# A change to a kernel

A Trainium2 kernel in Tile. Each change is traced through the code before it is run; then its result is given, and at the end why.

## The inputs

From the reference program:

~~~python
D_MODEL = 1024
BATCH = 1
SEQ = 256
DEPTH = 2
GRID_W = 64
CTX_LEN = 256
EPS = 1e-6
N_BRANCH = 3
M_HEADS = 4
M_DH = 128
M_WIDTH = M_HEADS * M_DH
M_CHUNK = 128
M_CONV = 3
M_FGATE_BIAS_LO = 3.0
M_FGATE_BIAS_HI = 6.0
A_HEADS = 8
A_NOPE = 64
A_ROPE = 32
A_VDIM = 64
A_QRANK = 384
A_KVRANK = 256
A_WIDTH = A_HEADS * A_VDIM
ATT_SCALE = (A_NOPE + A_ROPE) ** -0.5
Q_BLOCK = 128
ROPE_THETA = 10000.0
G_GROUPS = 4
G_CHUNK = 128
G_WIDTH = 512
G_DG = G_WIDTH // G_GROUPS
N_GROUPS = 4
EXP_PER_GROUP = 4
N_EXPERTS = N_GROUPS * EXP_PER_GROUP
TOP_K = 2
D_EXPERT = 512
IN_SPLIT = (M_WIDTH, M_WIDTH, M_WIDTH, M_WIDTH, 4 * M_HEADS, A_QRANK, A_KVRANK, A_ROPE,
            G_WIDTH, G_WIDTH, D_MODEL, D_MODEL, D_MODEL)
D_IN = sum(IN_SPLIT)
kernel_name = 'hybrid_mlstm_mla_gmlp_hmoe_diffusion_block'
~~~

The reference program's inputs, by name, type and shape:

~~~text
x: float32 [1, 256, 1024]
c: float32 [1, 1024]
ctx: float32 [1, 256, 1024]
c_ctx: float32 [1024]
w_ada: float32 [2, 1024, 6144]
b_ada: float32 [2, 6144]
norm1: float32 [2, 1024]
norm2: float32 [2, 1024]
final_norm: float32 [1024]
w_in: float32 [2, 1024, 6832]
m_conv: float32 [2, 3, 1024]
m_gate_b: float32 [2, 16]
m_norm: float32 [2, 512]
a_qnorm: float32 [2, 384]
a_wuq: float32 [2, 384, 768]
a_kvnorm: float32 [2, 256]
a_wukv: float32 [2, 256, 1024]
g_ws: float32 [2, 4, 128, 128]
g_bs: float32 [2, 4, 128]
g_vnorm: float32 [2, 512]
w_pa: float32 [2, 512, 1024]
w_pb: float32 [2, 512, 1024]
w_pc: float32 [2, 512, 1024]
w_out: float32 [2, 1024, 1024]
r_group: float32 [2, 1024, 4]
r_group_b: float32 [2, 4]
r_expert: float32 [2, 1024, 16]
r_expert_b: float32 [2, 16]
e_w1: float32 [2, 16, 1024, 512]
e_w3: float32 [2, 16, 1024, 512]
e_w2: float32 [2, 16, 512, 1024]
~~~

## The kernel

This version passes the check below. Parts that the changes do not touch are left out, as marked.

~~~python
from contextlib import ExitStack
import numpy as np
import concourse.bass as bass
import concourse.tile as tile
from concourse import mybir
from concourse.bass import ds
from concourse.masks import make_identity
from concourse._compat import with_exitstack
F32 = mybir.dt.float32
F32R = mybir.dt.float32r
BF16 = mybir.dt.bfloat16
I32 = mybir.dt.int32
# ... lines 13 to 17 left out
P = 128
D = 1024
KT = 8
TC = 256
# ... lines 22 to 29 left out
SEGS = ((0, 0, TC), (1, TC, T))
C_BADA, C_N1, C_N2, C_CONV, C_QN, C_KVN, C_MN, C_GVN, C_MGB, C_FN, NVEC = 0, 48, 56, 64, 88, 91, 93, 97, 101, 102, 110
O_MQ, O_MK, O_MV, O_MO, O_MG, O_AQ, O_AKV, O_AKR, O_GU, O_GV, O_BRA, O_BRB, O_BRC = (
    0, 512, 1024, 1536, 2048, 2064, 2448, 2704, 2736, 3248, 3760, 4784, 5808)
PRE0 = 19
HMIX = 3
POOL0 = (4,5,7,10)
GAT = (2, 1)
# ... lines 38 to 46 stand in the diff
PRE1 = 16
POST1 = 22
FIRST0 = ['b2']*4+['a']+['h']*4+['a']*2+['wa']*2+['w']*2+['h']*4+['b2']*4+['e2']*2+['t2']*4
RING0 = ['w']*2+['b2']*4+['wa']*2+['h']*8
# ... lines 51 to 61 stand in the diff
        return self.sb.tile(shape, dt, name=name or tag, tag=tag, bufs=TAGS[tag])
    def s(self, shape, dt, tag, name=None):
        return self.sp.tile(shape, dt, name=name or tag, tag=tag, bufs=SMALL.get(tag, 1))
    def mm(self):
        return self.pm.tile([P, 512], F32, name="mm", tag="mm")
    def bank(self, shape, name):
        return self.ps.tile(shape, F32, name=name, tag="sm")
def preload(g, after, func):
# ... lines 70 to 75 left out
ROWS = dict(a=4, b2=1, cz=1, t2=1, e2=1)
def unit_rows(tag):
    return ROWS.get(tag, 2)
def split_from(g, hi, lo, src, eng=None):
    g.nc.scalar.activation(hi, src, AF.Copy)
    (eng or g.nc.vector).tensor_tensor(lo, src, hi.bitcast(F32), op=ALU.subtract)
class Pipe:
    def __init__(self, g, tags, look, hl_tags):
        self.g, self.tags, self.look, self.hl_tags = g, tags, look, hl_tags
        self.units, self.items, self.raws, self.ready = [], [], {}, []
        self.single, self.half, self.loaded = False, None, 0
        self.pos = self.hl_i = self.pool = self.ahead = 0
    def add(self, key, parts, kt, nk, kind=""):
# ... lines 89 to 91 left out
        self.units.append((tag, [p[kt * P:(kt + nk) * P] for p in parts], nk))
        step = 2 if kind != "raw" else nk
        for o in range(0, nk, step):
            self.items.append((key, kt + o, min(step, nk - o), u, o, kind))
        return nk
    def add_matrix(self, key, parts, K, kind=""):
        kt = 0
        while kt < K:
            kt += self.add(key, parts, kt, K - kt, kind)
    def load(self, n):
        while self.loaded < min(n, len(self.units)):
            self.load_unit(self.loaded)
            self.loaded += 1
    def load_unit(self, u):
        g = self.g
        if u in self.raws:
            return
        tag, parts, nk = self.units[u]
        if tag == "x":
            o = 4 * (u % 2)
            raw = g.xT[:, o:o + 4, 0:TC].rearrange("p (r c) f -> p r c f", c=2)
            for c in range(2):
                g.nc.sync.dma_start(raw[:, 0:nk, c, :], parts[0][:, c * TC:(c + 1) * TC].rearrange("(k p) f -> p k f", p=P))
            self.raws[u] = (raw, 512)
            return
        if tag == "ah":
            if self.half is None:
                self.half = g.t([P, 2, 2, 512], F32, "a", "wraw")
                raw = self.half[:, 0]
            else:
                raw, self.half = self.half[:, 1], None
        else:
            raw = g.t([P, unit_rows(tag), 512], F32, tag, "wraw")
        off = 0
        for src in parts:
            w = src.shape[-1]
            g.nc.sync.dma_start(raw[:, 0:nk, off:off + w], src.rearrange("(k p) f -> p k f", p=P))
            off += w
        self.raws[u] = (raw, off)
    def fill(self, n):
        g = self.g
        while len(self.ready) < min(n, len(self.items)):
            _, _, nk, u, o, kind = self.items[len(self.ready)]
            self.load(u + 1 + self.ahead)
            raw, w = self.raws[u]
            if kind == "raw":
                self.ready.append(raw)
# ... lines 139 to 142 left out
            else:
                hi, lo = g.t([P, 2, 512], F32R, "wh", "whi"), g.t([P, 2, 512], F32R, "wl", "wlo")
            self.hl_i += 1
            if kind == "kv":
                for kk in range(nk):
                    split_from(g, hi[:, kk, :].rearrange("p (s h c) -> p h s c", s=2, c=64),
                               lo[:, kk, :].rearrange("p (s h c) -> p h s c", s=2, c=64),
                               raw[:, o + kk, :].rearrange("p (h s c) -> p h s c", s=2, c=64))
            else:
                eng = g.nc.gpsimd if self.pool and self.hl_i in self.pool else None
                n = 1 if self.single else nk
                for i in range(0, nk, n):
                    split_from(g, hi[:, i:i + n, 0:w], lo[:, i:i + n, 0:w], raw[:, o + i:o + i + n, 0:w], eng)
            self.ready.append((hi, lo))
# ... lines 157 to 166 left out
    def matrix(self, key, K):
        kt = 0
        while kt < K:
# ... lines 170 to 173 left out
            if self.g.ticking:
                tick(self.g)
# ... lines 176 to 178 left out
def fm_group(g, key, K, nch, rhs, ncols, evac):
    ps = [g.mm() for _ in range(nch)]
    for kt, nk, (hi, lo) in g.pipe.matrix(key, K):
# ... lines 182 to 188 left out
def tm_group(g, key, K, tiles, lhs, evac):
    ps = [g.mm() for _ in tiles]
    for kt, nk, (hi, lo) in g.pipe.matrix(key, K):
# ... lines 192 to 197 left out
def ada_load(g, l, col, w, k0, nk, tag):
    per = {"a": 8, "wa": 4, "h": 4}[tag] * 256 // w
    res = []
    for k in range(k0, k0 + nk, per):
        raw = g.t([P, per, w], F32, tag, "adw")
        g.nc.sync.dma_start(raw, g.w_ada[l][k * P:(k + per) * P, col:col + w].rearrange("(k p) f -> p k f", p=P))
        res += [raw[:, i, :] for i in range(per)]
    return res
class Ada:
    def __init__(self, g, l, pieces, w=512):
        self.g, self.l, self.pieces, self.w = g, l, pieces, w
        self.k = 0
    def left(self):
        return 2 * len(self.pieces) - self.k // 4
    def load(self, tag, ahead=0):
        k = self.k + 4 * ahead
        return ada_load(self.g, self.l, self.pieces[k // KT] * self.w, self.w, k % KT, 4, tag)
    def step(self, raws=None, hold=False):
        g = self.g
        nc, l, n, w = g.nc, self.l, len(self.pieces), self.w
        if raws is None:
            raws = self.load("wa")
        if self.k == 0:
            self.ps = g.bank([P, w], "adps")
        for raw in raws:
            j, k = self.k // KT, self.k % KT
            r = 32 * (k % 4)
            nc.tensor.matmul(self.ps[r:r + 32, :], g.sc62[:, k, 30 - 2 * j:62 - 2 * j], raw,
                             start=(j == 0 and k < 4), stop=(j == n - 1 and k >= 4))
            self.k += 1
        if not self.left() and not hold:
            self.finish()
    def finish(self):
        g = self.g
        nc, l, n, w = g.nc, self.l, len(self.pieces), self.w
        nch = w // P
        ev = g.t([P, 512], F32, "t2", "ev")[:, 0:w]
        nc.scalar.activation(ev, self.ps, AF.Copy)
        po = g.bank([P, nch, 32], "adpo")
        for c in range(nch):
            nc.tensor.matmul(po[:, c, 0:2 * n], ev[:, c * P:(c + 1) * P], g.lsel[:, 0:2 * n], start=True, stop=True)
        i = 0
        while i < n:
            m = i
            while m + 1 < n and self.pieces[m + 1] == self.pieces[m] + 1:
                m += 1
            a, b = nch * self.pieces[i], nch * (self.pieces[m] + 1)
            nc.vector.tensor_tensor(g.ada[l][:, a:b, :].rearrange("p (j c) s -> p c j s", c=nch),
                                    po[:, :, 2 * i:2 * m + 2].rearrange("p c (j s) -> p c j s", s=2),
# ... lines 247 to 259 stand in the diff
def norm_sums(g, xcols, width, dve_busy=False, ss=None):
    nc = g.nc
    n = len(xcols)
    ss = g.bank([P, 512], "ss") if ss is None else ss
    for i in range(n):
        sq = g.t([P, 512], F32, "t2", "sq")
        if i % 2 == 0 or dve_busy:
            nc.scalar.activation(sq[:, 0:width], xcols[i], AF.Square)
# ... lines 268 to 272 left out
def token_rstd(g, ss, ng, nt, dim, pt):
    nc = g.nc
    sp = g.t([P, 512], F32, "t2", "sp")
# ... lines 276 to 279 left out
    g.last = nc.scalar.activation(rs[:, 0:nt], pt[:, 0:nt], AF.Sqrt, scale=1.0 / dim, bias=g.eps)
    nc.vector.reciprocal(rs[:, 0:nt], rs[:, 0:nt])
    return rs
def norm_rstd(g, xcols, width, dim, ss=None, between=None):
# ... lines 284 to 290 left out
    for i in range(nt):
        nc.tensor.matmul(rr[:, i * P:(i + 1) * P], rs[:, i:i + 1].to_broadcast([P, P]), g.ident, start=True, stop=True)
    return rr
def modulation(g, l, which, A):
    nc = g.nc
    sh, sc, nv = (0, 8, C_N1) if which == 1 else (24, 32, C_N2)
    def scale(k, n):
        nc.vector.scalar_tensor_tensor(A[:, k:k + n, :], g.ada[l][:, sc + k:sc + k + n, :], 1.0,
                                       g.vec[l][:, nv + k:nv + k + n, None].to_broadcast([P, n, 2]), op0=ALU.add, op1=ALU.mult)
    return A, lambda k, s: g.ada[l][:, sh + k, s:s + 1], scale
def norm_mixer(g, l, between=None, then=None):
    nc = g.nc
    rr = norm_rstd(g, [g.xT[:, k, :] for k in range(KT)], T, D, g.ss, between)
# ... lines 304 to 306 left out
    A, B, scale = modulation(g, l, 1, g.s([P, KT, 2], F32, "A"))
    def chunk(k):
        if k % 2 == 0:
            scale(k, 2)
        u = g.t([P, 512], F32, "t2", "u")
        if l and k % HMIX:
            nc.vector.tensor_tensor(u, g.xT[:, k, :], rr, op=ALU.mult)
            for s, a, b in SEGS:
                nc.scalar.activation(u[:, a:b], u[:, a:b], AF.Identity, scale=A[:, k, s:s + 1], bias=B(k, s))
            split_from(g, g.h[k][:, 0, :], g.h[k][:, 1, :], u)
            return
        for s, a, b in SEGS:
            nc.vector.scalar_tensor_tensor(u[:, a:b], g.xT[:, k, a:b], A[:, k, s:s + 1], rr[:, a:b], op0=ALU.mult, op1=ALU.mult)
# ... lines 320 to 326 left out
def rotate(g, dst, src):
# ... lines 328 to 330 left out
    t2 = g.s([P, 256], F32, "rt")
    nc.vector.tensor_tensor(t2[R_LO, :], src[R_HI, :], g.rope[R_HI, 1, :], op=ALU.mult)
    nc.vector.tensor_tensor(dst, t1[R_LO, :], t2[R_LO, :], op=ALU.add)
def attention_proj(g, l):
    nc = g.nc
    w = g.w_in[l]
# ... lines 337 to 340 left out
    def ev1(c, ps):
        if c < 3:
            nc.scalar.activation(aqr[:, c, 0:wq], ps, AF.Copy)
# ... lines 344 to 348 left out
    fm_group(g, "akv", KT, 2, lambda k, c: h_cols(g, k, 0, T), [T, T],
             lambda c, ps: nc.scalar.activation(akr[:, c, :], ps, AF.Copy))
    def normed(raw, rr, n, width, col):
# ... lines 352 to 354 left out
        else:
            hi, lo = [g.t([P, n, width], F32R, "a", "nhl") for _ in range(2)]
        for c in range(n):
            u = g.t([P, 512], F32, "t2", "u")
            nc.vector.scalar_tensor_tensor(u[:, 0:width], raw[:, c, 0:width], g.vec[l][:, col + c:col + c + 1],
# ... lines 360 to 369 left out
    if l == 0:
        qt_ = [g.t([P, 4, 512], F32, "a", "qT") for _ in range(2)]
# ... lines 372 to 376 left out
    def uq(gi):
        def evq(c, ps):
            if c < 2:
                for i in range(2):
                    nc.scalar.activation(qT(gi * 4 + 2 * c + i)[0:64, 0:wq], ps[i * 64:(i + 1) * 64], AF.Copy)
                return
            for i in range(4 if lc else 0):
                nc.scalar.activation(qT(gi * 4 + i)[R_LO, 0:lc], ps[i * 32:(i + 1) * 32, 0:lc], AF.Copy)
            nc.vector.tensor_tensor(rs, ps[:, lc:wq], g.rope[:, 1, :], op=ALU.mult)
            nc.vector.tensor_tensor(rc, ps[:, lc:wq], g.rope[:, 0, :], op=ALU.mult)
        rs, rc = [g.s([P, 256], F32, "rt") for _ in range(2)]
# ... lines 388 to 396 left out
    kt_ = [g.t([P, 4, 512], F32, "a", "kT") for _ in range(2)]
    kT = lambda h: kt_[h // 4][:, h % 4, :]
    va = g.t([P, 4, 512], F32, "a", "va")
    def ukv(gi):
        _, _, (hi, lo) = g.pipe.next(("ukv", gi))
        psk = [g.mm() for _ in range(2)]
# ... lines 403 to 406 left out
        for c in range(2):
            for s in range(2):
                nc.scalar.activation(kt_[gi][0:64, c * 2 + s, :], psk[c][s * 64:(s + 1) * 64, :], AF.Copy)
# ... lines 410 to 417 left out
    for kt in kt_:
        nc.gpsimd.tensor_copy(kt[R_LO, :, :], g.gkr[R_LO, None, :].to_broadcast([32, 4, 512]))
# ... lines 420 to 429 left out
def attention(g, l, hp, qT, kT, va, yb):
# ... lines 431 to 433 left out
    for qt in range(q0, 4):
# ... lines 435 to 438 left out
        for h in (2 * hp, 2 * hp + 1):
# ... lines 440 to 442 left out
            nc.vector.tensor_reduce(mx, sc[:, 0:w], axis=AX.X, op=ALU.max)
            nm = g.s([P, 1], F32, "mx", "nm")
            nc.vector.tensor_scalar(nm, mx, -ASC, None, op0=ALU.mult)
            pr = g.t([P, 512], F32, "e1", "pr")
            rs = g.s([P, 1], F32, "ars")
            last = nc.scalar.activation(pr[:, 0:w], sc[:, 0:w], AF.Exp, scale=ASC, bias=nm, accum_out=rs)
# ... lines 449 to 466 left out
def mlstm_gates(g, l):
# ... lines 468 to 482 left out
    e2 = g.s([P, 4, 2, 4], F32, "ge", "ge2")
    nc.scalar.activation(e2, e, AF.Exp, scale=-1.0)
    e3 = g.s([P, 4, 2, 4], F32, "ge", "ge3")
    nc.scalar.activation(e3, e2, AF.Ln, bias=1.0)
# ... lines 487 to 557 left out
def conv_half(g, l, which):
# ... lines 559 to 562 left out
    def evac(c, ps):
        col = C_CONV + which * 4 + c
        wt = lambda tap: g.vec[l][:, col + 8 * tap:col + 8 * tap + 1]
        z = y[:, c, lo_t:T]
        nc.scalar.activation(z, ps, AF.Copy, scale=wt(1))
# ... lines 568 to 599 left out
def mlstm(g, l, gates, qc, kc, ktok, v1):
# ... lines 601 to 608 left out
    for j in range(4):
        for d in range(2):
# ... lines 611 to 613 left out
            if j < 3:
                kw = g.t([P, NH, 129], F32, "b2", "kw")
                nc.vector.tensor_tensor(kw, v1[:, t], ee[:, 2, j, d, :, None].to_broadcast([P, NH, 129]), op=ALU.mult)
                Cn = g.t([P, NH, 129], F32, "b2", "C")
                for hp in range(2):
                    pc = g.bank([P, 2, 129], "pc")
                    for h in (0, 1):
                        hh = hp * 2 + h
                        nc.tensor.matmul(pc[:, h, :], ktok[:, t, hh * P:(hh + 1) * P], kw[:, hh, :], start=True, stop=True)
                    if j == 0:
                        nc.scalar.activation(Cn[:, hp * 2:hp * 2 + 2, :], pc, AF.Copy)
                    else:
                        for h in (0, 1):
                            hh = hp * 2 + h
                            nc.vector.scalar_tensor_tensor(Cn[:, hh, :], Cst[d][:, hh, :], ee[:, 3, j, d, hh:hh + 1], pc[:, h, :], op0=ALU.mult, op1=ALU.add)
            if need_out:
                if t not in ST:
# ... lines 631 to 633 left out
                    ST[t] = g.t([P, NH, P], F32, "cz", "ST")
                    nc.scalar.activation(ST[t], ps, AF.Copy)
                pw = g.bank([P, NH, P], "pw")
                for h in range(NH):
                    r = d * 4 + h
                    nc.tensor.matmul(pw[:, h, :], g.identb, g.mask[d], start=True, stop=False)
                    nc.tensor.matmul(pw[:, h, :], g.lselb[0:96, r:r + 1].to_broadcast([96, P]), nM[:, j, :], start=False, stop=True)
                W = g.t([P, NH, P], F32, "e1", "W")
                for h in range(NH):
                    last = nc.scalar.activation(W[:, h, :], pw[:, h, :], AF.Exp, bias=a_[:, j, d, h:h + 1])
                PT = g.t([P, NH, P], F32, "e1", "PT")
                nc.vector.tensor_tensor(PT, ST[t], W, op=ALU.mult)
                nd = g.t([P, NH, 129], F32, "b2", "nd")
                for hp in range(2):
                    hsl = slice(hp * 2, hp * 2 + 2)
                    if j > 0:
# ... lines 650 to 652 left out
                        nc.vector.tensor_tensor(nd[:, hsl, :], pi, ee[:, 1, j, d, hsl, None].to_broadcast([P, 2, 129]), op=ALU.mult)
# ... lines 654 to 664 left out
                if t not in done:
                    nc.vector.tensor_tensor(hs[:, t], nd[:, :, 0:128], dn[:, :, None].to_broadcast([P, NH, P]), op=ALU.mult)
                    done.add(t)
                else:
                    hb = g.t([P, NH, P], F32, "e2", "hb")
                    nc.vector.tensor_tensor(hb, nd[:, :, 0:128], dn[:, :, None].to_broadcast([P, NH, P]), op=ALU.mult)
# ... lines 671 to 676 left out
def gate_proj(g, l):
    nc = g.nc
    w = g.w_in[l]
# ... lines 680 to 682 left out
    for off in (O_MO, O_GV):
        dst = g.t([P, 4, 512], F32, "a", "gp")
        tm_group(g, ("gp", off), KT, tiles, lambda k, t: h_cols(g, k, t * P, (t + 1) * P),
                 lambda t, ps, dst=dst: nc.scalar.activation(dst[:, t, :], ps, AF.Copy))
        res.append(dst)
    gu = g.t([P, 4, 512], F32, "a", "gu")
    fm_group(g, "gu", KT, 4, lambda k, c: h_cols(g, k, lo_t, T), [T - lo_t] * 4,
             lambda c, ps: nc.scalar.activation(gu[:, c, lo_t:T], ps, AF.Copy))
    return res[0], res[1], gu
def group_squares(g, ms, src, tiles, eng=None):
    nc = g.nc
    for t in tiles:
        sq = g.t([P, 4, P], F32, "t2", "sqg")
        v = src(t)
        (eng or nc.vector).tensor_tensor(sq, v, v, op=ALU.mult)
        nc.vector.tensor_reduce(ms[:, t, :], sq, axis=AX.X, op=ALU.add)
def gmlp(g, l, gv, gu, ms, after):
# ... lines 700 to 702 left out
    gws = g.t([P, 4, P], F32, "t2", "gws")
    nc.gpsimd.dma_start(gws, g.gws_d[l])
    gbs = g.t([P, 4, P], F32, "t2", "gbs")
    nc.gpsimd.dma_start(gbs, g.gbs_d[l:l + 1].to_broadcast([P, 4, P]))
# ... lines 707 to 712 left out
    with g.tc.issue_after(last.ins):
        last = nc.scalar.activation(sl, sl, AF.Sqrt, scale=1.0 / P, bias=g.eps)
    nc.vector.reciprocal(sl, sl)
    ms = ms[:, 0]
    def gated():
        yc = g.t([P, 4, 512], F32, "a", "yc")
        for t in tiles:
            v = grp(t)
            nc.vector.tensor_tensor(v, v, ms[:, t, :, None].to_broadcast([P, 4, P]), op=ALU.mult)
            ps = g.bank([P, 4, P], "pg")
            for c in range(4):
                nc.tensor.matmul(ps[:, c, :], v[:, c, :], gws[:, c, :], start=True, stop=True)
            y = g.t([P, 4, P], F32, "t2", "yg")
            ts_ = slice(t * P, (t + 1) * P)
            for c in range(4):
                nc.vector.scalar_tensor_tensor(y[:, c, :], ps[:, c, :], g.vec[l][:, C_GVN + c:C_GVN + c + 1], gbs[:, c, :], op0=ALU.mult, op1=ALU.add)
# ... lines 729 to 731 left out
def mlstm_out(g, l, hs, smo, ms, after):
# ... lines 733 to 737 left out
    for t in tiles:
        y = g.t([P, NH, P], F32, "t2", "ym")
        nc.vector.tensor_tensor(y, hs[:, t], ms[:, t, :, None].to_broadcast([P, NH, P]), op=ALU.mult)
        nc.vector.tensor_tensor(y, y, smo[:, t, :].rearrange("p (h c) -> p h c", c=P), op=ALU.mult)
        pt = g.bank([P, 4, P], "pt")
        for c in range(4):
            nc.tensor.transpose(pt[:, c, :], y[:, c, :], g.ident)
        for c in range(4):
            nc.scalar.activation(ya[:, c, t * P:(t + 1) * P], pt[:, c, :], AF.Copy, scale=g.vec[l][:, C_MN + c:C_MN + c + 1])
    return ya
def hi_lo(g, wd, name):
    if wd == T:
        return [g.t([P, 4, T], F32R, "a", name) for _ in range(2)]
    t = g.t([P, 2, 4, wd], F32R, "a", name)
    return t[:, 0], t[:, 1]
def branch(g, l, off, yx, y, mode, yHL=None, between=None):
# ... lines 754 to 759 left out
    for half in range(2):
        sg = [None] * 4
        def ev(c, ps, half=half):
            sg[c] = g.t([P, 512], F32, "b2", "sg")
# ... lines 764 to 770 left out
        def ev2(c, ps, half=half):
            dst = y[half][:, c, 0:wd]
            if mode == 0:
                nc.vector.tensor_tensor(dst, ps, sg[c][:, 0:wd], op=ALU.mult)
            else:
                t = g.t([P, 512], F32, "cz", "bt")
                nc.vector.tensor_tensor(t[:, 0:wd], ps, sg[c][:, 0:wd], op=ALU.mult)
                if mode == 1:
                    nc.vector.tensor_tensor(dst, dst, t[:, 0:wd], op=ALU.add)
                else:
                    nc.vector.tensor_tensor(t[:, 0:wd], dst, t[:, 0:wd], op=ALU.add)
# ... lines 782 to 785 left out
def mixer_seq(g, l):
    w = g.w_in[l]
    cols = lambda m, a, n=512: m[:, a:a + n]
    seq = [("aq", [cols(w, O_AQ, 384), g.w_gk[l]], KT, ""), ("akv", [cols(w, O_AKV, 256)], KT, "")]
# ... lines 790 to 792 left out
    for i in range(2):
        seq += [(("uq", i), [cols(g.w_uq2[l], i * 384, 384)], 3, ""), (("ukv", i), [cols(g.a_wukv[l], i * 512)], 2, "kv")]
# ... lines 795 to 797 left out
    seq += [(("gp", o), [cols(w, o)], KT, "") for o in (O_MO, O_GV)] + [("gu", [cols(w, O_GU)], KT, "")]
    for off, wp in ((O_BRB, g.w_pb), (O_BRC, g.w_pc), (O_BRA, g.w_pa)):
        for half in range(2):
            o = off + half * 512
            seq += [(("br", o), [cols(w, o)], KT, ""), (("pr", o), [cols(wp[l], half * 512)], 4, "")]
    seq += [(("out", i), [cols(g.w_out[l], i * 512)], KT, "") for i in range(2)]
    return seq
def mixer(g, l):
# ... lines 806 to 812 stand in the diff
        for i in range(4):
            for gi in (i, 4 + i):
# ... lines 815 to 830 stand in the diff
            b = Ada(g, 0, (i, 4 + i), 256)
            for gi in b.pieces:
                b.step(raws[gi], True)
            return b
        first = []
        chunk = norm_mixer(g, l, lambda: first.append(modulate(0)), lambda: first[0].finish())
        def pair(i):
            if i:
                modulate(i).finish()
            chunk(2 * i)
            chunk(2 * i + 1)
        pair(0)
        pair(1)
        g.first = [(lambda i=i: pair(i)) for i in range(2, 4)]
    else:
# ... lines 846 to 857 stand in the diff
    group_squares(g, ms[:, 1], lambda t: hs[:, t], out_tiles(l), nc.gpsimd)
    gated, last = gmlp(g, l, gv, gu, ms, last)
    wd = T if l == 0 else TC
    y = []
    def room():
        if l == 0:
            y.append(g.t([P, 4, T], F32, "a", "y"))
        elif not y:
# ... lines 866 to 874 left out
            ys[O_BRA] = mlstm_out(g, l, hs, smo, ms[:, 1], last)
    def early1(p):
        for u in EARLY1[p]:
            g.st.load_unit(u)
    if l:
        g.st = stream_pairs(g)
    branch(g, l, O_BRB, yb, y, 0, between=between)
    if l:
# ... lines 883 to 888 stand in the diff
    if l == 0:
        for k in range(0, KT, 2):
            nc.sync.dma_start(g.xT[:, k:k + 2, :], g.x_t[:, k:k + 2, :])
    branch(g, l, O_BRA, ys[O_BRA], y, 2, yHL)
    if l == 0:
        g.router = router_prep(g, l)
    else:
        early1(6)
    if l == 0:
        z = g.t([P, 512], F32, "cz", "zeros")
        nc.gpsimd.memset(z, 0.0)
        for i in range(4):
            nc.gpsimd.dma_start(g.fsum[i * P:(i + 1) * P, :].rearrange("p (q f) -> p q f", q=2), z[:, None, :].to_broadcast([P, 2, 512]))
    lo_t = 0 if l == 0 else TC
    wd = T - lo_t
    segs = [s for s in SEGS if s[1] >= lo_t]
    for half in range(2):
        def ev(c, ps, half=half):
            j = half * 4 + c
            for s, x0, x1 in segs:
                nc.vector.scalar_tensor_tensor(g.xT[:, j, x0:x1], ps[:, x0 - lo_t:x1 - lo_t], g.ada[l][:, 16 + j, s:s + 1],
                                               g.xT[:, j, x0:x1], op0=ALU.mult, op1=ALU.add)
        fm_group(g, ("out", half), KT, 4,
# ... lines 912 to 918 stand in the diff
    e = g.s([P, 4] + shape[2:], F32, tag)[:, 0:shape[1]]
    w4 = g.w4[:, None, :] if n == 1 else g.w4[:, None, None, :]
    nc.vector.tensor_tensor(e, v, vmax.to_broadcast(shape), op=ALU.is_equal)
    nc.vector.tensor_tensor(e, e, w4.to_broadcast(shape), op=ALU.mult)
    m = g.s([P, 4] + shape[2:-1] + [1], F32, tag + "m")[:, 0:shape[1]]
    nc.vector.tensor_reduce(m, e, axis=AX.X, op=ALU.max)
    nc.vector.tensor_tensor(o, e, m.to_broadcast(shape), op=ALU.is_equal)
def router_prep(g, l):
    nc = g.nc
    segs = SEGS if l == 0 else SEGS[1:]
    rw = g.t([P, KT, 32], F32, "b2", "rw")
    nc.gpsimd.dma_start(rw, g.rw_d[l])
    A, B, scale = modulation(g, l, 2, g.cp.tile([P, KT, 2], F32, name="A2", tag="A2"))
    scale(0, KT)
    rwa = g.t([P, 2, KT, 32], F32, "b2", "rwa")
    for s, _, _ in segs:
        nc.vector.tensor_tensor(rwa[:, s], rw, A[:, :, s:s + 1].to_broadcast([P, KT, 32]), op=ALU.mult)
    pB = g.bank([P, 2], "pB")
    for k in range(KT):
        q = 32 * (k % 4)
        nc.tensor.matmul(pB[q:q + 32, :], rw[:, k, :], g.ada[l][:, 24 + k, :], start=(k < 4), stop=(k >= 4))
# ... lines 940 to 942 left out
    for s in range(2):
        nc.tensor.matmul(pcB[:, s, :], evB[:, s:s + 1].to_broadcast([P, P]), g.lsel, start=True, stop=True)
    cb = g.cp.tile([P, 2, 32], F32, name="cb", tag="cb")
    nc.vector.tensor_tensor(cb, pcB, g.rb[l][:, None, :].to_broadcast([P, 2, 32]), op=ALU.add)
    diag = {}
    ns = len(segs)
    tiles = [g.t([P, 4, P], F32, tag, "diag") for tag in ("e1", "e1", "e2", "e2")[0:2 * ns]]
    for k in range(KT):
        for j, (s, _, _) in enumerate(segs):
            o = k * ns + j
            diag[k, s] = tiles[o // 4][:, o % 4, :]
            nc.gpsimd.tensor_scalar(diag[k, s], g.ident, A[:, k, s:s + 1], None, op0=ALU.mult)
    pb = g.bank([P, P], "pbr")
    nc.tensor.matmul(pb[0:16, :], g.ada[l][:, 24:32, :].rearrange("p a b -> p (a b)"), g.ident, start=True, stop=True)
    br = g.s([16, P], F32, "r8", "br")
    nc.scalar.activation(br, pb[0:16, :], AF.Copy)
    nc.gpsimd.dma_start(g.brd[l], br)
    if l == 0:
        rows = g.t([P, 2, D], F32, "a", "shift")
        rows = {s: [rows[:, s, q * 512:(q + 1) * 512] for q in range(2)] for s in range(2)}
    else:
        rows = {1: [g.t([P, 512], F32, "e2", "shift") for _ in range(2)]}
    for s in rows:
        for q in range(2):
            nc.gpsimd.dma_start(rows[s][q].rearrange("p (k f) -> p k f", f=P),
                                g.brd[l].rearrange("(k s) f -> s k f", s=2)[s:s + 1, q * 4:q * 4 + 4, :].to_broadcast([P, 4, P]))
    return rwa, cb, diag, rows
def route(g, l):
# ... lines 971 to 976 left out
    if l == 0:
        r.xg = [g.t([P, 2, D], F32, "a", "xg") for _ in range(2)]
        for t in r.xg:
            nc.gpsimd.memset(t, 0.0)
    rwa, cb, diag, rows = g.router
# ... lines 982 to 984 left out
    def turned(q):
        res = []
        for i in range(nt):
# ... lines 988 to 991 left out
            res.append(pt.rearrange("p c f -> p (c f)"))
# ... lines 993 to 998 left out
    rs = token_rstd(g, ss, 4, nt, D, g.mm())
# ... lines 1000 to 1002 left out
    le = g.t([P, 512], F32, "t2", "le")
    nc.scalar.activation(le[:, 0:Tm], pl[:, 0:Tm], AF.Copy)
# ... lines 1005 to 1013 left out
    for q in range(2):
        f = slice(q * 512, (q + 1) * 512)
        for i in range(nt):
            h = r.tok[:, i, f] if l else g.t([P, 512], F32, "b2", "htok")
            if WHO[l][q * nt + i] == "1":
                nc.scalar.activation(h, pts[i], AF.Copy, scale=rs[:, i:i + 1])
                nc.gpsimd.tensor_tensor(h, h, rows[seg(i)][q], op=ALU.add)
            else:
                nc.vector.scalar_tensor_tensor(h, pts[i], rs[:, i:i + 1], rows[seg(i)][q], op0=ALU.mult, op1=ALU.add)
# ... lines 1023 to 1031 left out
    sm4 = lambda name, *d: g.s([P, 4] + list(d), F32, name)[:, 0:nt]
    v1 = sm4("v1m", 4, 1)
    nc.vector.tensor_reduce(v1, el, axis=AX.X, op=ALU.max)
    gm = sm4("gm", 1)
    nc.vector.tensor_reduce(gm, gl, axis=AX.X, op=ALU.max)
# ... lines 1037 to 1040 left out
    e2 = sm4("e2r", 4, 4)
    nc.vector.scalar_tensor_tensor(e2, o[0], -3.0e38, el, op0=ALU.mult, op1=ALU.add)
    v2 = sm4("v2m", 4, 1)
    nc.vector.tensor_reduce(v2, e2, axis=AX.X, op=ALU.max)
    first_argmax(g, o[1], e2, v2, s44, "eq")
    r.Ek = Ek = sm("Ek", [P, 2, 4, 4, 4])
    for k in range(2):
        nc.vector.tensor_tensor(Ek[:, k, 0:nt], o[k], sel[:, :, :, None].to_broadcast(s44), op=ALU.mult)
# ... lines 1049 to 1061 left out
    def weights():
# ... lines 1063 to 1065 left out
        nc.vector.tensor_reduce(mc, rk[:, nt, :], axis=AX.X, op=ALU.max)
# ... lines 1067 to 1069 left out
        nc.vector.tensor_tensor(gd[:, :, 0:4], gl, gm.to_broadcast(s4), op=ALU.subtract)
# ... lines 1071 to 1073 left out
        nc.vector.tensor_reduce(gd[:, :, 4:5], d, axis=AX.X, op=ALU.add)
# ... lines 1075 to 1077 left out
        nc.vector.tensor_reduce(gs, ge[:, :, 0:4], axis=AX.X, op=ALU.add)
# ... lines 1079 to 1086 left out
        for k, dst in ((0, r.wE), (1, w2)):
            nc.vector.tensor_tensor(dst, Ek[:, k, 0:nt].rearrange("p t a b -> p t (a b)"), pw[:, :, k:k + 1].to_broadcast([P, nt, 16]), op=ALU.mult)
# ... lines 1089 to 1091 left out
def overflow_tokens(g, r, i, x):
    nc = g.nc
    for q in range(2):
# ... lines 1095 to 1100 left out
        for c in range(4):
            nc.tensor.transpose(pt[:, c, :], row[:, c * P:(c + 1) * P], g.ident)
        nc.scalar.activation(x[q], pt, AF.Copy)
def overflow_expert(g, l, x, e, put):
    nc = g.nc
    def product(ps, lhs, wsrc, K, cols):
        for k in range(K):
            raw = g.s([P, 512], F32, "ow")
# ... lines 1109 to 1123 left out
        py = g.mm()
        product(py, lambda k: gt[:, k, :], g.e_w2, 4, slice(q * 512, (q + 1) * 512))
        put(q, py)
def overflow(g, l, r, cap, put_tile):
    nc = g.nc
    nt = r.nt
    wt = g.s([P, 4, 16], F32, "ovw")
# ... lines 1131 to 1145 left out
def moe_rows(g, r, st, cap=P):
# ... lines 1147 to 1261 left out
    for e in range(NE):
# ... lines 1263 to 1285 left out
        if e == OVER0:
            cnt = nc.values_load(r.mci[0:1, 0:1], min_val=0, max_val=T)
            with g.tc.If(cnt > cap):
                def put(i, acc):
                    for q in range(2):
                        rows = g.fsum[i * P:(i + 1) * P, q * 512:(q + 1) * 512]
# ... lines 1292 to 1315 left out
def moe_chip(g, r, st, cap=64):
# ... lines 1317 to 1322 left out
    def prep(gi):
        oh = g.t([P, 2, 2, P], F32, "e1", "oh2")
# ... lines 1325 to 1330 left out
        x = g.t([P, KT, P], F32, "wh", "x1")
        for q in range(2):
# ... lines 1333 to 1337 left out
            if q == 0:
                nc.scalar.activation(x[:, 0:4, :], pt, AF.Copy)
# ... lines 1340 to 1342 left out
    def weights(oh):
        pc = g.bank([P, 2, P], "pcw")
        for i in range(nt):
            nc.tensor.transpose(pc[:, i, :], oh[:, 1, i, :], g.ident)
        sw = g.s([P, 1], F32, "sw1")
        nc.vector.tensor_reduce(sw, pc.rearrange("p a b -> p (a b)"), axis=AX.X, op=ALU.max)
        C = g.t([P, 2 * P], F32R, "e2", "C")
        nc.vector.tensor_scalar(C, pc.rearrange("p a b -> p (a b)"), 0.0, None, op0=ALU.is_gt)
# ... lines 1351 to 1353 left out
    def second(gi, G, sw, C):
# ... lines 1355 to 1358 left out
        for c in range(4):
            nc.tensor.transpose(pt[:, c, :], G[:, c * P:(c + 1) * P], g.ident)
        gt = g.t([P, 4, P], F32, "b2", "gt")
        nc.scalar.activation(gt, pt, AF.Copy)
        yh = g.t([P, D], F32R, "wl", "yh")
        yl = [None if whole(gi, q) else g.t([P, 512], F32R, "cz", "yl") for q in range(2)]
        for q in range(2):
            py = g.bank([P, 512], "py")
            for kt, nk, raws in paired(st, ("y", gi, q), 4):
                for kk in range(nk):
                    k = kt + kk
                    for s in range(2):
                        hs = slice(s * cap, (s + 1) * cap)
                        nc.tensor.matmul(py[hs, :], gt[:, k, hs], raws[s][:, kk, :], start=(k == 0), stop=(k == 3))
            f = slice(q * 512, (q + 1) * 512)
            if whole(gi, q):
                yw = g.t([P, 512], F32, "cz", "yw")
                nc.scalar.activation(yw, py, AF.Copy, scale=sw)
                continue
            nc.scalar.activation(yh[:, f], py, AF.Copy, scale=sw)
            nc.vector.scalar_tensor_tensor(yl[q], py, sw, yh[:, f].bitcast(F32), op0=ALU.mult, op1=ALU.subtract)
        for q in range(4):
# ... lines 1381 to 1391 left out
            for c in range(2):
                k = q * 2 + c
                to_x(k, pf[:, c, :])
                sq = g.t([P, 512], F32, "t2", "sq")
# ... lines 1396 to 1398 left out
    def to_x(k, f):
        x = g.xT[:, k, TC:T]
        nc.vector.scalar_tensor_tensor(x, f, g.ada[1][:, 40 + k, 1:2], x, op0=ALU.mult, op1=ALU.add)
# ... lines 1402 to 1405 left out
    for gi in range(n):
        x, oh = xs.pop(gi)
        ph = [g.mm() for _ in range(2)]
        for w in range(2):
# ... lines 1410 to 1413 left out
            for kt, nk, raws in paired(st, ("h", gi, w), KT):
                for kk in range(nk):
                    k = kt + kk
                    for s in range(2):
                        hs = slice(s * cap, (s + 1) * cap)
                        nc.tensor.matmul(ph[w][hs, :], x[:, k, hs], raws[s][:, kk, :], start=(k == 0), stop=(k == KT - 1))
        G = g.t([P, 512], F32, "b2", "G")
# ... lines 1421 to 1424 left out
        if gi == 1:
            cnt = nc.values_load(r.mci[0:1, 0:1], min_val=0, max_val=T)
            with g.tc.If(cnt > cap):
                def put(i, acc):
                    for q in range(2):
                        pt = g.bank([P, 4, P], "pt")
                        for c in range(4):
                            nc.tensor.transpose(pt[:, c, :], acc[q][:, c * P:(c + 1) * P], g.ident)
# ... lines 1433 to 1438 left out
    ss = [g.mm()[:, 0:1] for _ in range(nt)]
    second(*pend)
    return ss
def paired(st, key, K):
    kt = 0
    while kt < K:
# ... lines 1445 to 1449 left out
def stream_rows(g):
    n0 = len(FIRST0)
    st = Pipe(g, lambda i: FIRST0[i] if i < n0 else RING0[(i - n0) % len(RING0)], 3, ["w", "a"])
# ... lines 1453 to 1456 left out
    for e in range(NE):
        at = [0, 0]
        while min(at) < KT:
# ... lines 1460 to 1465 left out
def stream_pairs(g):
    n0 = len(FIRST1)
    st = Pipe(g, lambda i: FIRST1[i // 2] if i < 2 * n0 else RING1[(i // 2 - n0) % len(RING1)], 0, [])
    st.ahead = 8
    def add(key, srcs, K, most=4):
        kt = 0
        while kt < K:
            for s in range(2):
                nk = st.add(key + (s,), [srcs[s]], kt, min(most, K - kt), "raw")
            kt += nk
    def ys(gi):
        for q in range(2):
            last = gi == NE // 2 - 1 and q == 1
            add(("y", gi, q), [w2_view(g, 1, 2 * gi + s, q) for s in range(2)], 4, 1 if last else 4)
    for gi in range(NE // 2):
        for w, src in enumerate((g.e_w1, g.e_w3)):
            add(("h", gi, w), [src[1, 2 * gi + s] for s in range(2)], KT)
        if gi:
            ys(gi - 1)
# ... lines 1485 to 1496 stand in the diff
    g.gws_d, g.gbs_d, g.rw_d = gws, gbs, rw
    g.cp = cp = ctx.enter_context(tc.tile_pool(name="cp", bufs=1))
    g.sb = ctx.enter_context(tc.tile_pool(name="sb", bufs=1))
    g.pm = ctx.enter_context(tc.tile_pool(name="pm", bufs=4, space=PSUM))
    g.ps = ctx.enter_context(tc.tile_pool(name="ps", bufs=4, space=PSUM))
    dp = ctx.enter_context(tc.tile_pool(name="dp", bufs=1, space=DRAM))
    g.ticking = False
    g.first = []
    g.ss = None
    def const(name, shape, src=None, dt=F32, eng=None):
        t = cp.tile(shape, dt, name=name, tag=name)
        if src is not None:
# ... lines 1509 to 1515 stand in the diff
        nc.sync.dma_start(g.xT[:, k:k + 4, :], x_t[:, k:k + 4, :])
    preload(g, nc.scalar.activation(g.sc62[:, :, 30:32], cs, AF.Silu), AF.Sqrt)
    g.vec = [const("vec0", [P, NVEC], vecs[0])]
    g.lsel = const("lsel", [P, 32], lsel)
    g.ident = const("ident", [P, P])
    make_identity(nc, g.ident)
    g.ones = const("ones", [P, P])
    nc.gpsimd.memset(g.ones, 1.0)
    g.eps = const("eps", [P, 1])
    nc.gpsimd.memset(g.eps, EPS)
    g.triF = const("triF", [P, P])
    nc.gpsimd.affine_select(g.triF, g.ones, [[1, P]], ALU.is_ge, 0.0, base=0, channel_multiplier=-1)
    g.triB = const("triB", [P, P])
    nc.gpsimd.affine_select(g.triB, g.ones, [[-1, P]], ALU.is_ge, 0.0, base=0, channel_multiplier=1)
    g.anti = const("anti", [P, P])
    nc.gpsimd.affine_select(g.anti, g.ones, [[1, P]], ALU.is_equal, 0.0, base=-(P - 1), channel_multiplier=1)
    g.identb = const("identb", [P, P], dt=BF16)
    nc.vector.tensor_copy(g.identb, g.ident)
    g.onesb = const("onesb", [P, P], dt=BF16)
    nc.vector.tensor_copy(g.onesb, g.ones)
    slt = g.t([P, 512], F32, "t2", "sltf")[:, 0:P]
    nc.vector.tensor_tensor(slt, g.triF, g.ident, op=ALU.subtract)
    g.slt = const("slt", [P, P], dt=BF16)
    nc.vector.tensor_copy(g.slt, slt)
    io = g.t([P, 512], F32, "t2", "iotaf")[:, 0:P]
    nc.gpsimd.iota(io, [[1, P]], base=1, channel_multiplier=0, allow_small_or_imprecise_dtypes=True)
    g.iota = const("iota", [P, P], dt=BF16)
    nc.vector.tensor_copy(g.iota, io)
    g.w4 = const("w4", [P, 4])
    nc.gpsimd.iota(g.w4, [[-1, 4]], base=4, channel_multiplier=0, allow_small_or_imprecise_dtypes=True)
    g.mask = [const(f"mask{d}", [P, P], dt=BF16) for d in range(2)]
    for m, tri in zip(g.mask, (g.triF, g.triB)):
        nc.vector.tensor_scalar(m, tri, -1.0, 1.0e30, op0=ALU.add, op1=ALU.mult)
    io = const("tokens", [P, 4])
    nc.gpsimd.iota(io, [[P, 4]], base=-256, channel_multiplier=1, allow_small_or_imprecise_dtypes=True)
    g.pln = const("pln", [P, 4, 2], dt=BF16)
    nc.vector.memset(g.pln[:, :, 1:2], -BIG)
    nc.vector.tensor_copy(g.pln[:, :, 0:1], io[:, :, None])
    g.lselb = const("lselb", [P, 32], dt=BF16)
    nc.gpsimd.tensor_copy(g.lselb, g.lsel)
    g.rb = [const(f"rb{l}", [P, 32], rb[l:l + 1, :].to_broadcast([P, 32]), eng=nc.gpsimd) for l in range(2)]
    g.rope = const("rope", [P, 2, 256], rope, eng=nc.gpsimd)
    g.swap = const("swap", [P, P], swap, eng=nc.gpsimd)
    g.vec.append(const("vec1", [P, NVEC], vecs[1], eng=nc.gpsimd))
    g.ada = [const(f"ada{l}", [P, 48, 2]) for l in range(2)]
# ... lines 1561 to 1567 stand in the diff
    for u in sorted(range(PRE0), key=lambda u: FIRST0[u] in ("w", "wa")):
        st.load_unit(u)
    st.load(PRE0)
    with tc.tile_pool(name="moe0", bufs=1) as g.sp:
# ... lines 1572 to 1578 stand in the diff
    g.tok = g.t([P, 2, D], F32, "a", "ht")
    st.load(PRE1)
    with tc.tile_pool(name="moe1", bufs=1) as g.sp:
        r = route(g, 1)
        r.weights()
        st.load(POST1)
        ss = moe_chip(g, r, st)
        rr = g.bank([P, TC], "rr")
        for i, s in enumerate(ss):
            rs = g.s([P, 1], F32, "frs")
            nc.scalar.activation(rs, s, AF.Sqrt, scale=1.0 / D, bias=g.eps)
            nc.vector.reciprocal(rs, rs)
            nc.tensor.matmul(rr[:, i * P:(i + 1) * P], rs.to_broadcast([P, P]), g.ident, start=True, stop=True)
        o = g.t([P, KT, 256], F32, "a", "o")
        for k in range(KT):
            nc.vector.scalar_tensor_tensor(o[:, k, :], g.xT[:, k, TC:T], g.vec[1][:, C_FN + k:C_FN + k + 1], rr, op0=ALU.mult, op1=ALU.mult)
            if k % 2:
                nc.sync.dma_start(out[:, k - 1:k + 1, :], o[:, k - 1:k + 1, :])
def host_layout(inputs):
    f = lambda n: np.asarray(inputs[n])
    A = {}
    xa = np.concatenate([f('ctx')[0], f('x')[0]], axis=0)
    A['x_t'] = xa.T.reshape(KT, P, T).transpose(1, 0, 2)
    A['c_t'] = np.stack([f('c_ctx'), f('c')[0]], axis=-1).reshape(KT, P, 2).transpose(1, 0, 2)
    vecs = np.zeros((2, NVEC, P), np.float32)
    col = lambda a: a.reshape(2, -1, P)
    vecs[:, C_BADA:C_N1] = col(f('b_ada'))
    vecs[:, C_N1:C_N2] = col(f('norm1'))
    vecs[:, C_N2:C_CONV] = col(f('norm2'))
    vecs[:, C_CONV:C_QN] = col(f('m_conv'))
    vecs[:, C_QN:C_KVN] = col(f('a_qnorm'))
    vecs[:, C_KVN:C_MN] = col(f('a_kvnorm'))
    vecs[:, C_MN:C_GVN] = col(f('m_norm'))
    vecs[:, C_GVN:C_MGB] = col(f('g_vnorm'))
# ... lines 1613 to 1619 stand in the diff
    gk[:, :, 0:16] = w_in[:, :, O_MG:O_MG + 16]
    kr = w_in[:, :, O_AKR:O_AKR + 32]
    gk[:, :, 64:96] = kr
    gk[:, :, 96:112] = kr[:, :, 16:32]
    gk[:, :, 112:128] = kr[:, :, 0:16]
    A['w_gk'] = gk
    uq = f('a_wuq').reshape(2, 384, AH, 96)
    uq = uq.reshape(2, 384, 2, 4, 96)
    A['w_uq2'] = np.concatenate([uq[..., 0:64].reshape(2, 384, 2, 256), uq[..., 64:96].reshape(2, 384, 2, 128)], axis=-1).reshape(2, 384, 768)
    A['a_wukv'] = f('a_wukv')
    A['gws'] = f('g_ws').transpose(0, 3, 1, 2)
    A['gbs'] = f('g_bs')
    for n in ('w_pa', 'w_pb', 'w_pc', 'w_out'):
        A[n] = f(n)
    r = np.zeros((2, D, 32), np.float32)
    r[:, :, 0:4] = f('r_group')
    r[:, :, 4:20] = f('r_expert')
    A['rw'] = r.reshape(2, KT, P, 32).transpose(0, 2, 1, 3)
    rb = np.zeros((2, 32), np.float32)
    rb[:, 0:4] = f('r_group_b')
    rb[:, 4:20] = f('r_expert_b')
    A['rb'] = rb
    for n in ('e_w1', 'e_w3', 'e_w2'):
        A[n] = f(n)
    half = 16
    rows = 256 // 64
    rr = np.repeat(np.arange(rows, dtype=np.float32), 64)
    cc = np.tile(np.arange(64, dtype=np.float32), rows)
    inv = (np.float32(10000.0) ** (-np.arange(0, half, 2, dtype=np.float32) / np.float32(half))).astype(np.float32)
    ang = np.concatenate([rr[:, None] * inv, cc[:, None] * inv], axis=-1).astype(np.float32)
    co, si = np.cos(ang).T.astype(np.float32), np.sin(ang).T.astype(np.float32)
    rope = np.zeros((P, 2, 256), np.float32)
# ... lines 1652 to 1656 left out
    A['rope'] = rope
    pr = np.arange(P)
    A['lsel'] = (pr[:, None] % 32 == np.arange(32)[None, :]).astype(np.float32)
    A['swap'] = -(pr[:, None] == (pr ^ 16)[None, :]).astype(np.float32)
    return {k: np.ascontiguousarray(v) for k, v in A.items()}
_OUT = (P, KT, 256)
def from_chip(o):
    return np.ascontiguousarray(np.asarray(o).transpose(2, 1, 0)).reshape(1, 256, D)
# ... lines 1665 to 1671 stand in the diff
        args.append(nc.dram_tensor(f"in_{name}", a.shape, mybir.dt.from_np(a.dtype), kind="ExternalInput").ap())
    args.append(nc.dram_tensor("out_0", _OUT, F32, kind="ExternalOutput").ap())
    with tile.TileContext(nc) as tc:
        block_kernel(tc, *args)
    r = _run(nc, [arrays], core_ids=[0])
    return from_chip(r.results[0]["out_0"])
~~~

## The check

Each version is built for the chip and then run in the instruction-level simulator with its race detector on. The run must end, and the outputs must be finite and agree with the reference within bounds. A version can fail by a data race, a semaphore race, a deadlock, NaN or inf, wrong values, a read of memory that it has not written, or a refusal by the build. The simulator fills memory that was never written with NaN and refuses most reads of bytes that still belong to an earlier tile. Tile gives a tile its slot at its first write; tiles of one tag take their slots in the order in which the code first writes them, while other ready work may be reordered; a deadlock over slots is found when the kernel is built. The race detector takes semaphore waits and drains, with what follows from them, as order. Queue order serves between TensorE's matmuls and transposes, except in the row-tile case below; on another engine it does not order a compute instruction's write after an earlier compute instruction's read, whatever the distance. It also counts as data races, when nothing orders them, two engines on one PSUM bank and 32-partition quadrant, reads included; two matmuls from different row tiles of one tiling mode into one bank and quadrant; and two Pool instructions in which different Q7 cores both read or both write the same 16 partitions, the cores being counted from each operand's start partition. A wait on an engine's compute instruction covers its earlier compute instructions. Most reads of SBUF or PSUM bytes last written under another tensor's name are refused, padding included.

## Change 1, to the kernel above

~~~diff
--- before.py
+++ after.py
@@ -38,9 +38,6 @@
 OUT = (3, 4)
 AHEAD0 = 8
 LATE = 2
-LATER = 8
-TAIL = 5
-START1 = 8
 WHO0 = "00010011"
 WHO1 = "00100000"
 POST0 = 19
@@ -51,11 +48,10 @@
 FIRST1 = ["x"]+["h","h","h","h","w","wa","a","a","a","ah"]+["t2"]*2
 RING1 = ["h","h","h","h","w","wa","a","a","a","ah"]
 TURN = 8
-START0 = 18
 OVER0 = 4
 EARLY1 = ((0, 1), (14, 15), (16, 17), (), (), (), ())
 WHO = ("01010101", "0101")
-TAGS = dict(a=9, w=2, wa=2, wh=2, wl=2, h=8, t2=4, e1=2, e2=2, cz=2, b2=6)
+TAGS = dict(ad=2, a=9, w=2, wa=2, wh=2, wl=2, h=8, t2=4, e1=2, e2=2, cz=2, b2=6)
 SMALL = dict(r8=2, rt=2, gkr=1, mx=4, ars=4, ge=2, dn=2, oh=9, A=2, eq=2, eqm=2, tb=2, sw1=2, frs=2)
 class Ctx:
     def t(self, shape, dt, tag, name=None):
@@ -247,13 +243,36 @@
                                     g.vec[l][:, C_BADA + a:C_BADA + b].rearrange("p (j c) -> p c j", c=nch)[:, :, :, None].to_broadcast([P, nch, m + 1 - i, 2]),
                                     op=ALU.add)
             i = m + 1
+class Rows:
+    def __init__(self, g, chunks):
+        self.g, self.chunks = g, list(chunks)
+        self.raws, self.k = [], 0
+    def left(self):
+        return len(self.chunks) - self.k
+    def load(self, n):
+        g = self.g
+        while len(self.raws) < min(n, len(self.chunks)):
+            l, j, _ = self.chunks[len(self.raws)]
+            raw = g.t([P, D], F32, "ad", "adw")
+            r = (j - 16 if l == 0 else 32 + j) * P
+            g.nc.sync.dma_start(raw, g.w_adt[r:r + P, :])
+            self.raws.append(raw)
+    def step(self):
+        g = self.g
+        self.load(self.k + 2)
+        l, j, conds = self.chunks[self.k]
+        raw = self.raws[self.k]
+        for s in conds:
+            out = raw if s == conds[-1] else g.t([P, D], BF16, "t2", "prod")
+            g.nc.vector.tensor_tensor_reduce(out=out, in0=raw, in1=g.cbc[:, s, :], scale=1.0,
+                                             scalar=g.vec[l][:, C_BADA + j:C_BADA + j + 1], op0=ALU.mult, op1=ALU.add,
+                                             accum_out=g.ada[l][:, j, s:s + 1])
+        self.raws[self.k] = None
+        self.k += 1
 def tick(g, n=1):
     for _ in range(n):
-        if g.pending:
-            b = g.pending[0]
-            b.step()
-            if not b.left():
-                g.pending.pop(0)
+        if g.rows.left():
+            g.rows.step()
 def early(g):
     if g.first:
         g.first.pop(0)()
@@ -806,7 +825,7 @@
     nc = g.nc
     seq = mixer_seq(g, l)
     if l == 0:
-        g.pipe = Pipe(g, lambda i: ("w", "wa")[i % 2] if i < START0 else "w", 1, ["w"])
+        g.pipe = Pipe(g, lambda i: ("w", "wa")[i % 2], 1, ["w"])
         for m in seq:
             g.pipe.add_matrix(*m)
         raws = {}
@@ -815,16 +834,11 @@
                 raws[gi] = ada_load(g, 0, gi * 256, 256, 0, KT, "a")
             g.pipe.load(i + 1)
     else:
-        g.pipe = Pipe(g, lambda i: "w" if i < START1 else ("w", "wa")[i % 2], 1, ["w"])
+        g.pipe = Pipe(g, lambda i: ("w", "wa")[i % 2], 1, ["w"])
         for m in seq:
             g.pipe.add_matrix(*m)
-        g.pipe.load(1)
+        g.pipe.load(2)
         g.pipe.single = True
-        b = g.pending[0]
-        raws = [b.load("h", i) for i in range(TAIL)]
-        for i in range(TAIL):
-            b.step(raws[i])
-        g.pipe.load(2)
     g.h = [g.t([P, 2, T], F32R, "h") for _ in range(KT)]
     if l == 0:
         def modulate(i):
@@ -846,12 +860,10 @@
         chunk = norm_mixer(g, l)
         for k in range(KT):
             chunk(k)
-        g.ticking = True
+    g.ticking = True
     yb, gates, conv_q, last = attention_proj(g, l)
     qc, kc, ktok, v1 = conv_proj(g, l, conv_q, last)
     hs, last = mlstm(g, l, gates, qc, kc, ktok, v1)
-    if l == 0:
-        g.ticking = True
     smo, gv, gu = gate_proj(g, l)
     g.pipe.fill(g.pipe.pos + 2)
     ms = g.s([P, 2, 4, 4], F32, "ms")
@@ -883,6 +895,7 @@
         early1(0)
     branch(g, l, O_BRC, ys[O_BRC], y, 1, between=lambda p: l and early1(p))
     if l:
+        tick(g, g.rows.left())
         g.router = router_prep(g, l)
         early1(5)
     yHL = [hi_lo(g, wd, "yHL") for _ in range(2)]
@@ -912,7 +925,7 @@
                  lambda k, c: (yHL[k // 4][0][:, k % 4, 0:wd], yHL[k // 4][1][:, k % 4, 0:wd]), [wd] * 4, ev)
     g.ticking = False
     if l == 0:
-        tick(g, sum(b.left() for b in g.pending))
+        tick(g, g.rows.left())
 def first_argmax(g, o, v, vmax, shape, tag):
     nc = g.nc
     n = len(shape) - 2
@@ -1485,12 +1498,12 @@
     ys(NE // 2 - 1)
     return st
 @with_exitstack
-def block_kernel(ctx, tc, x_t, c_t, vecs, w_ada, w_in, w_gk, w_uq2, a_wukv, gws, gbs, w_pa, w_pb, w_pc, w_out,
+def block_kernel(ctx, tc, x_t, c_t, vecs, w_ada, w_adt, w_in, w_gk, w_uq2, a_wukv, gws, gbs, w_pa, w_pb, w_pc, w_out,
                  rw, rb, e_w1, e_w3, e_w2, rope, lsel, swap, out):
     nc = tc.nc
     g = Ctx()
     g.nc, g.tc = nc, tc
-    g.w_ada, g.w_in, g.w_gk, g.w_uq2, g.a_wukv = w_ada, w_in, w_gk, w_uq2, a_wukv
+    g.w_ada, g.w_adt, g.w_in, g.w_gk, g.w_uq2, g.a_wukv = w_ada, w_adt, w_in, w_gk, w_uq2, a_wukv
     g.x_t = x_t
     g.w_pa, g.w_pb, g.w_pc, g.w_out = w_pa, w_pb, w_pc, w_out
     g.e_w1, g.e_w3, g.e_w2 = e_w1, e_w3, e_w2
@@ -1509,7 +1522,7 @@
             (eng or nc.scalar).dma_start(t, src)
         return t
     cs = const("cs", [P, KT, 2], c_t, eng=nc.sync)
-    g.sc62 = const("sc62", [P, KT, 62])
+    g.sc62 = g.t([P, KT, 62], F32, "b2", "sc62")
     nc.vector.memset(g.sc62, 0.0)
     g.xT = const("xT", [P, KT, T])
     for k in range(0, KT, 4):
@@ -1561,7 +1574,18 @@
     g.brd = [dp.tile([16, P], F32, name=f"brd{l}", tag=f"brd{l}") for l in range(2)]
     g.h2d = dp.tile([512, D], F32, name="h2d", tag="h2d")
     g.fsum = dp.tile([512, D], F32, name="fsum", tag="fsum")
-    g.pending = [Ada(g, l, range(a, b)) for l, a, b in ((0, 4, 8), (0, 8, 12), (1, 0, 4), (1, 4, LATER))]
+    g.cbc = const("cbc", [P, 2, D])
+    for s in range(2):
+        for q in range(2):
+            pc = g.bank([P, 512], "pcc")
+            for c in range(4):
+                nc.tensor.matmul(pc[:, c * P:(c + 1) * P], g.sc62[:, q * 4 + c, 30 + s:31 + s].to_broadcast([P, P]), g.ident, start=True, stop=True)
+            dst = g.cbc[:, s, q * 512:(q + 1) * 512]
+            if q:
+                nc.vector.tensor_copy(dst, pc)
+            else:
+                nc.scalar.activation(dst, pc, AF.Copy)
+    g.rows = Rows(g, [(0, j, (0, 1)) for j in range(16, 48)] + [(1, j, (0, 1)) for j in range(16)])
     with tc.tile_pool(name="mx0", bufs=1) as g.sp:
         mixer(g, 0)
     st = stream_rows(g)
@@ -1572,7 +1596,7 @@
         r = route(g, 0)
         st.load(POST0)
         moe_rows(g, r, st)
-    g.pending = [Ada(g, 1, range(LATER, 12))]
+    g.rows = Rows(g, [(1, j, (1,)) for j in range(16, 48)])
     with tc.tile_pool(name="mx1", bufs=1) as g.sp:
         mixer(g, 1)
     st = g.st
@@ -1613,7 +1637,9 @@
     vecs[:, C_MGB, 0:16] = f('m_gate_b')
     vecs[:, C_FN:C_FN + 8] = f('final_norm').reshape(1, 8, P)
     A['vecs'] = vecs.transpose(0, 2, 1)
-    A['w_ada'] = f('w_ada')
+    A['w_ada'] = f('w_ada')[0:1, :, 0:2 * D]
+    wt = f('w_ada').transpose(0, 2, 1)
+    A['w_adt'] = np.concatenate([wt[0, 2 * D:], wt[1]], axis=0)
     w_in = f('w_in')
     A['w_in'] = w_in
     gk = np.zeros((2, D, P), np.float32)
@@ -1665,7 +1691,7 @@
 def kernel(**inputs):
     import concourse.bacc as _bacc
     from concourse.bass_utils import run_bass_kernel_spmd as _run
-    nc = _bacc.Bacc("TRN2", target_bir_lowering=False, num_devices=1)
+    nc = _bacc.Bacc("TRN2", target_bir_lowering=False, num_devices=1, dynamic_dma_scratch_size=2048)
     arrays, args = {}, []
     for name, a in host_layout(inputs).items():
         arrays[f"in_{name}"] = a
~~~

### Trace

1. The hunks, in order.
- `LATER`, `TAIL`, `START1`, `START0` are removed; tag `ad` is added with 2 slots.
- Class `Rows` is new: it loads `[P, D]` F32 tiles (tag `ad`) from `g.w_adt`, runs `tensor_tensor_reduce` against `g.cbc`, and writes `g.ada[l][:, j, s]`; scratch `prod` is BF16 in tag `t2`. `tick` now steps `g.rows`.
- Both mixer pipes alternate `w`/`wa` from unit 0; the layer-1 `Ada` tail (tag `h`) is removed.
- `g.ticking = True` now stands before `attention_proj` for both layers.
- Layer 1 flushes rows before `router_prep`; layer 0 flushes at the mixer's end.
- New input `w_adt`; `sc62` moves from pool `cp` to tag `b2`; new constant `cbc` built through banks `pcc`.
- Host: `w_ada` is cut to layer 0, columns 0..2047; `w_adt` is the transposed remainder.
- `dynamic_dma_scratch_size=2048` is passed to the builder.

2. Row indices. `w_adt` holds `wt[0, 2048:]` (4096 rows) then `wt[1]` (6144 rows): 10240 rows. Layer 0: j=16 gives r=0, original column 2048 = 16·128; j=47 gives r=3968, ending at 4096. Layer 1: j=0 gives r=4096, j=47 gives r=79·128=10112, ending at 10240. Partition p of `raw` is output column j·128+p, which matches `g.vec[l][:, C_BADA + j]`. The remaining `ada_load` reads gi·256 for gi up to 7, ending at column 2048, inside the cut array.

3. `cbc`. The stationary operand is `sc62[:, k, 30+s]` broadcast along columns, so out[m, n] = Σp sc62[p, k, 30+s]·ident[p, n] = sc62[n, k, 30+s] on every partition m. With k = q·4+c it lands at `cbc[:, s, q*512 + c*128 + n]`, feature k·128+n, the layout of `c_t`. Each matmul has `start=True, stop=True` on its own columns; the Trainium skill, PSUM — Partial Sum Buffer, states that such a start clears bits and not data. All 2×1024 columns are written, and each bank has one reading engine.

4. Values in `step`. For conds (0, 1): s=0 writes `prod`, s=1 overwrites `raw` in place, element for element. The s=1 write follows the s=0 read on VectorE; queue order does not give that, but both name the tile `raw`, outside any critical section, so Tile tracks the dependency. Does the bias count once? `scalar` is the bias column with `op1=ALU.add`; whether it seeds the sum once depends on the builder's definition, which is not printed. `prod` is 1024×2 = 2048 bytes, the size of the `[P, 512]` F32 `t2` tiles. `accum_out` is fp32 in `g.ada`; only the discarded elementwise output is BF16. Whether the low-precision check examines `out`, or the sum is taken after rounding, the Trainium skill does not say. Rounding would give about 2^-9 relative error per term for s=0 only.

5. Who writes `g.ada` before each read? Layer 0 columns 0..15 still come from `modulate`. Columns 24..39 are read by `router_prep(g, 0)`, which has no flush before it; they are chunks 8..23, so 24 ticks are needed. `matrix` ticks inside its loop over items of 2 k-rows: aq 4, akv 4, gp 8, gu 4 give 20, and branches B, C, A give 2·(4+2)=12 each if they go through `fm_group`, before counting `conv_proj`. That is at least 56 against 48 chunks, so columns 16..47 and layer 1's 0..15 precede `router_prep` and the out evacuation. Any gating on ticks in lines 170 to 178 is left out; unused-looking constants such as `TURN` may sit there.

6. Layer 1 columns 16..47 are written for s=1 only. Readers: the out evacuation uses `segs` with start ≥ TC, so s=1; `to_x` reads `1:2`. `router_prep` reads both: `scale(0, KT)` reads `g.ada[l][:, 32:40, :]`, the `pB` matmul reads `g.ada[l][:, 24 + k, :]`, and `pb` reads `g.ada[l][:, 24:32, :]` whole. Who writes `g.ada[1][:, 24:40, 0]`? `const(f"ada{l}", [P, 48, 2])` has no source and no memset follows it in the printed lines; lines 1561 onward shown in the diff are DRAM tiles and `cbc`. The first `Rows` covers layer 1 only for j in 0..15. The removed `Ada.finish` wrote both conditions through `rearrange("p (j c) s -> p c j s")`. No writer remains for s=0 of columns 16..47.

7. Following it. The first such read is `scalar_tensor_tensor(A[:, 0:8, :], g.ada[1][:, 32:40, :], ...)` in `router_prep(g, 1)`, after the flush. Half its input elements, the s=0 ones, were never written under the name `ada1`. Pool `cp` is entered first and `ada1` has its own tag with one slot, so these bytes are fresh and hold NaN. The check lists a read of unwritten memory as a failure, and this read occurs on every schedule.

8. Where the NaN goes if the read is tolerated. `A[:, :, 0]` is NaN but `rwa` and `diag` use only s=1. `pB[:, 0]` is NaN; a moving column affects only its own output column. `pcB[:, 0, :]` and `cb[:, 0]` are NaN; route's use of `cb` is left out. In `pb`, lhsT columns (a, b=0) give NaN rows 0, 2, ..., 14 only, since contraction runs over partitions and odd rows stay clean. `br` and `brd[1]` carry those NaN rows into a DMA; `rows[1]` reads only s=1. NaN thus appears on the way in PSUM, `br` and DRAM, though it need not reach the output.

9. Slots. Tag `ad`: step k loads up to k+2 tiles, so k and k+1 are live, and tile k+1 takes the slot of k−1, whose last reader was issued a step earlier; 2 slots suffice. Its load on the sync queue waits on VectorE work that precedes it in program order. Tag `t2`: `prod` is freed after one instruction; during `branch`, `gws` and `gbs` may hold 2 of 4 slots, leaving room. Tag `b2`: `sc62` is 8·62·4 = 1984 bytes and is held until the last `modulate` in `g.first`, with 5 slots left. Tag `wa`: the removed `Ada` loads free it, so both slots serve the pipe.

10. Space. Growth per partition: `ad` 2×4096 = 8192, `cbc` 8192, less about 1984 for `sc62` (b2 slots already hold 4·129·4 = 2064), net about 14400 bytes. The scratch shrinks from 16384 to 2048, giving back 14336. The net is within some 64 bytes of zero, or exactly zero if `sc62` was padded to 2048; the total cannot be formed from the printed lines. A smaller descriptor ring could constrain the GpSimd broadcast DMAs; the Trainium skill, Debugging Trainium Hangs, names descriptor overflow of that carveout, but counts against 2048 bytes are not given.

11. Weighing. A build refusal over space, the BF16 output or the descriptor ring is possible and would come first, but no printed line establishes it. The read of `g.ada[1][:, 32:40, 0]` and `[:, 24:32, 0]` in `router_prep(g, 1)` is certain. The forecast is failure by a read of unwritten memory, with NaN on the way as the second reading, and a pass only if confined NaN goes unflagged.

Verdict before the run: it reads memory that it has not written, or goes out of bounds (chance of passing: 17 in 100).

### Result

The version read memory that it had not written, or went out of bounds.

~~~text
RuntimeError: Attempt to read data for sbuf tensor ada1_133 (id: 35) accessed memory that's partially uninitialized
~~~

## Why change 1 failed

Another version passed the same check. Against the failing version:

~~~diff
--- before.py
+++ after.py
@@ -1571,6 +1571,7 @@
     g.swap = const("swap", [P, P], swap, eng=nc.gpsimd)
     g.vec.append(const("vec1", [P, NVEC], vecs[1], eng=nc.gpsimd))
     g.ada = [const(f"ada{l}", [P, 48, 2]) for l in range(2)]
+    nc.gpsimd.memset(g.ada[1][:, 16:48, 0:1], 0.0)
     g.brd = [dp.tile([16, P], F32, name=f"brd{l}", tag=f"brd{l}") for l in range(2)]
     g.h2d = dp.tile([512, D], F32, name="h2d", tag="h2d")
     g.fsum = dp.tile([512, D], F32, name="fsum", tag="fsum")
~~~

The message names a read of the partly uninitialized tensor `ada1`. The second `Rows` is built as `[(1, j, (1,)) for j in range(16, 48)]`, so `accum_out=g.ada[l][:, j, s:s + 1]` writes only s=1 there; the first `Rows` covers layer 1 only for `range(16)`. `const(f"ada{l}", [P, 48, 2])` has no source, so `g.ada[1][:, 16:48, 0]` has no writer. In the passing kernel, `Ada.finish` wrote both conditions of every piece. `router_prep` for layer 1 reads both: `scale(0, KT)` reads columns 32..39, and the `pB` and `pb` matmuls read columns 24..31. The message does not name the instruction; the reader is likely one of these. The rule comes from the message and the check: most reads of SBUF or PSUM must find bytes last written under that tensor's name.

The repair `nc.gpsimd.memset(g.ada[1][:, 16:48, 0:1], 0.0)` writes exactly those 32 entries per partition. It supplies placeholder zeros, not true modulation values; where the printed layer-1 code picks a condition from columns 16..47 it takes s=1 (`SEGS[1:]`, `rows = {1: ...}`, `g.ada[1][:, 40 + k, 1:2]`), while `pcB` and `cb` carry both; the repaired version passed in the simulator. On a chip (not run) stale bytes would likely stay in the s=0 results, but the use of `cb` in `route` is not printed, so the code does not settle harm.

The trace in hindsight. Steps 6 and 7 decided it, by the right cause: no writer for s=0 of columns 16..47 of `ada1`. The message does not confirm that `scale(0, KT)` was the first reader. Step 5 counts "gp 8, gu 4 give 20, and branches B, C, A give 2·(4+2)=12 each ... at least 56" before `router_prep`. Branch A runs after `router_prep` in layer 1 only; in layer 0 it precedes it, so 56 holds there. That count is therefore not false. Step 6 has one false phrase, "The removed `Ada.finish`": the method stays and layer 0 still calls it; what the change removes are the pending `Ada` objects, such as `Ada(g, 1, range(LATER, 12))`. Settled: the build accepted the space, the BF16 `prod` and the 2048-byte scratch, and the repaired pass closes the bias and tick doubts in the simulator. Steps 4, 5, 8 and 10 rested on unprinted lines.

To carry over. When a change makes a producer write only part of a table (here one condition of two), list every reader's slice, including whole-axis reads such as `[:, a:b, :]` whose extra results are discarded, and find a writer for each element read.
